# A change to a kernel

A Trainium2 kernel in raw Bass. Each change is traced through the code before it is run; then its result is given, and at the end why.

## The inputs

From the reference program:

~~~python
D_MODEL = 1024
BATCH = 1
SEQ = 1024
DEPTH = 1
ROPE_THETA = 10000.0
EPS = 1e-6
Q_BLOCK = 128
MLA_HEADS = 4
MLA_Q_RANK = 256
MLA_KV_RANK = 256
MLA_NOPE_DIM = 128
MLA_ROPE_DIM = 64
MLA_V_DIM = 128
DIFF_HEADS = 4
DIFF_QK_DIM = 64
DIFF_V_DIM = 2 * DIFF_QK_DIM
MIX_WIDTH = MLA_HEADS * MLA_V_DIM + DIFF_HEADS * DIFF_V_DIM
IN_SPLITS = (MLA_Q_RANK, MLA_KV_RANK, MLA_ROPE_DIM,
             DIFF_HEADS * 2 * DIFF_QK_DIM, DIFF_HEADS * 2 * DIFF_QK_DIM, DIFF_HEADS * DIFF_V_DIM)
IN_COLS = sum(IN_SPLITS)
N_GROUPS = 4
EXPERTS_PER_GROUP = 8
N_EXPERTS = N_GROUPS * EXPERTS_PER_GROUP
TOP_K = 2
D_EXPERT = 512
MOE_BLOCK = 128
CHUNK = 64
N_MIXERS = 2
CONV_WIDTH = 3
N_HEADS = 16
HEAD_DIM = D_MODEL // N_HEADS
LEFT_CHUNKS = 8
BAND = (LEFT_CHUNKS + 1) * CHUNK
MAX_REL_DIST = 256
N_REL = 2 * MAX_REL_DIST + 1
D_FF = (((8 * D_MODEL + 2) // 3 + 255) // 256) * 256
N_CONV_LAYERS = (DEPTH + N_MIXERS - 1) // N_MIXERS
N_ATTN_LAYERS = DEPTH // N_MIXERS
N_ADA = 6
def setup_inputs(seed=0):
    out = dict(first_inputs(seed))
    for name, value in second_inputs(seed + 1).items():
        if name != "x":
            out[name + "_2"] = value
    return out
def setup_inputs(seed=0):
    import zlib
    import numpy as np
    out = dict(_drawn_inputs(seed))
    spreads = {}
    factors = {'norm1_g': 8.0,
     'q_a_norm_g': 8.0,
     'w_q_up': 2.856,
     'kv_a_norm_g': 8.0,
     'lambda_q1': 8.0,
     'lambda_k1': 2.744,
     'lambda_q2': 200.0,
     'lambda_k2': 2.971,
     'subln_g': 8.0,
     'norm2_g': 4.373,
     'b_router_group': 8.0,
     'b_router_expert': 8.0,
     'norm_gains_2': 3.707}
    for name, (base, spread) in spreads.items():
        noise = np.random.default_rng([zlib.crc32(name.encode()), seed]).standard_normal(out[name].shape)
        drawn = base * np.exp(spread * noise) if base else spread * noise
        out[name] = __import__('jax').numpy.asarray(drawn.astype(out[name].dtype))
    for name, factor in factors.items():
        out[name] = (out[name] * factor).astype(out[name].dtype)
    return out
~~~

## The kernel

This version passes the check below. Parts that the changes do not touch are left out, as marked.

~~~python
from contextlib import ExitStack
import numpy as np
import concourse.bass as bass
from concourse import mybir
ALU = mybir.AluOpType
ACT = mybir.ActivationFunctionType
F32 = mybir.dt.float32
F32R = mybir.dt.float32r
U32 = mybir.dt.uint32
AX_X = mybir.AxisListType.X
ds = bass.ds
P = 128
T = 1024
D = 1024
NT = T // P
KD = D // P
HALF = 512
EPS = 1e-6
QR, KVR, NOPE, ROPE, VD = 256, 256, 128, 64, 128
# ... lines 20 to 42 left out
def sems(nc, g, names):
    made = [nc.alloc_semaphore(n) for n in names.split()]
    g.sems += made
    return made
def sum_columns(pe, out, acc, ones):
# ... lines 48 to 50 left out
def sum_rows(pe, out, acc, ones):
# ... lines 52 to 55 left out
def load_piece(eng, job, k, row, done):
    w, b, cond, section, at = job
# ... lines 58 to 62 left out
def add_piece(dve, job, k, row, acc, step):
    cond = job[2]
    if k == 0:
        o = dve.tensor_scalar(acc, row, cond[:, 0:1], None, ALU.mult)
    elif k < KD:
        o = dve.scalar_tensor_tensor(out=acc, in0=row, scalar=cond[:, k:k + 1], in1=acc, op0=ALU.mult, op1=ALU.add)
    else:
        o = dve.tensor_tensor(acc[0:1, :], acc[0:1, :], row[0:1, :], ALU.add)
    o.then_inc(step, 1)
PIECE = KD + 1
# ... lines 73 to 75 left out
def three_passes(pe, out, stat, mov, start, stop):
    for n, (i, j) in enumerate(((0, 0), (1, 0), (0, 1))):
        o = pe.matmul(out, stat[i], mov[j], start=start and n == 0, stop=stop and n == 2)
    return o
# ... lines 80 to 87 left out
def diff_attention(nc, g, a, h_t, h_at):
# ... lines 89 to 94 left out
    with ExitStack() as ctx:
# ... lines 96 to 110 left out
        x_in = (x_in0, x_in1, x_in2, x_in3, x_in4, x_in5, x_in6, x_in7)
        sec_in = (sec_in0, sec_in1, sec_in2, sec_in3, sec_in4, sec_in5, sec_in6, sec_in7)
        def sb(name, shape, dt=F32):
            return ctx.enter_context(nc.sbuf_tensor("ad_" + name, shape, dt))
# ... lines 115 to 118 left out
        raw, rot = [spare[:, j, :] for j in range(3)], spare[:, 3, :]
# ... lines 120 to 123 left out
        qt = [[x[:, j, :] for j in range(2)] for x in (even, odd)]
        kt = [[x[:, 2 + j, :] for j in range(2)] for x in (even, odd)]
# ... lines 126 to 138 left out
        ps = ctx.enter_context(nc.psum_tensor("ad_ps", [P, 2, T], F32))
        ptr = ctx.enter_context(nc.psum_tensor("ad_ptr", [P, NT, P], F32))
        po = ctx.enter_context(nc.psum_tensor("ad_po", [P, HALF], F32))
        pj = ctx.enter_context(nc.psum_tensor("ad_pj", [P, HALF], F32))
# ... lines 143 to 151 left out
        acc = nc.alloc_sbuf_tensor_at("m_acc", [P, 2, D], F32, offset=e0_at)
# ... lines 153 to 168 left out
        for j, group in enumerate(col_rows):
            at = 0
            for name, _, n in group:
                g.col[name] = g.vcol[:, j, at:at + n]
                at += n
# ... lines 174 to 176 left out
        halves = (slice(0, HALF), slice(HALF, T))
        def quad(s):
# ... lines 179 to 184 stand in the diff
            else:
                eng.wait_ge(proj, 2 * (c - LAT) + 2)
        with nc.Block(no_gpsimd_drain=True) as block:
# ... lines 188 to 196 left out
            def _(sp):
                def load(c):
                    if c >= 2:
                        sp.wait_ge(w_low, 2 * (c - 2) + 2)
                    c0 = 4 * P if c < LAT else col0[(c - LAT) % 3] + ((c - LAT) // 3) * P
# ... lines 202 to 221 left out
                for j, group in enumerate(col_rows):
                    at = 0
# ... lines 224 to 259 left out
            def _(pe):
# ... lines 261 to 275 left out
                def section(i):
                    pe.wait_ge(part, KD * (i + 1))
                    sum_columns(pe, pcol[:, i * KD:(i + 1) * KD], acc[:, i, :], g.ones).then_inc(pcol_done, 1)
                def latents():
# ... lines 280 to 282 left out
                    for k in range(KD):
                        pe.wait_ge(lw_low, k + 1)
                        pe.wait_ge(h_low, k + 1)
                        for c in range(4):
                            for hf in range(2):
                                to = (ps[:, c, halves[hf]] if c < 2 else pss[:, halves[hf]] if c == 2 else (pj, po)[hf][:])
# ... lines 289 to 292 left out
                def shared_latent():
                    pe.wait_ge(lat_raw, 1)
                    for hf in range(2):
                        for k in range(KD):
                            if hf == 0 and k % 4 == 0:
                                pe.wait_ge(w_low, k // 4 + 1)
                            o = three_passes(pe, ps[0:ROPE, 0, halves[hf]], [v[:, k, 0:ROPE] for v in w], [v[:, k, halves[hf]] for v in h_t],
# ... lines 300 to 303 left out
                            pe.wait_ge(lat_raw, 3)
                            sum_squares(0)
# ... lines 306 to 317 stand in the diff
                            between()
                    o.then_inc(proj, 1)
# ... lines 320 to 393 left out
            def _(act):
                def w_leading(c, p):
# ... lines 396 to 404 left out
                    part, m = slice(4 * p, 4 * p + 4), width(c)
                    act.activation(w[0][:, part, 0:m], raw_w[:, c % 2, part, 0:m], ACT.Copy).then_inc(w_high, 1)
# ... lines 407 to 413 left out
                def evict(c, hf):
                    n, j = c // 3, c % 3
                    act.wait_ge(proj, 2 * c + hf + 1)
                    if n and j < 2:
# ... lines 418 to 424 stand in the diff
                        act.wait_ge(lat_out, 32)
                    act.activation((qt, kt)[j][n % 2][0], raw[j], ACT.Copy).then_inc(qk_high, 1)
# ... lines 427 to 552 left out
            def _(dve):
# ... lines 554 to 558 left out
                def w_rest_part(c, p):
                    if c >= CHUNKS:
                        return
                    part, m = slice(4 * p, 4 * p + 4), width(c)
# ... lines 563 to 770 left out
def mla_attention(nc, g, a, finished, jobs):
    scale = float(QH) ** -0.5
    STEPS = HEADS * NT
    FIRST = (("pe", 0), ("pe", 1), ("q", 0), ("q", 1), ("v", 0), ("v", 1), ("k", 0), ("k", 1))
# ... lines 775 to 783 left out
    place = {job: n for n, job in enumerate(order)}
    def lows(n):
        return sum(1 for job in order[:n] if job[0] in "qkt")
    with ExitStack() as ctx:
# ... lines 788 to 792 left out
        def sb(name, shape, dt=F32):
            return ctx.enter_context(nc.sbuf_tensor("am_" + name, shape, dt))
# ... lines 795 to 797 left out
        acc = sb("macc", [P, D])
        pieces = PIECE * len(jobs)
        w = [sb(f"w{j}", [P, 2, QH + KVH], F32R) for j in range(2)]
        qraw = sb("qraw", [ROPE, T])
        rot = sb("rot", [ROPE, T])
        vraw = sb("vraw", [P, T])
        shared = nc.alloc_sbuf_tensor_at("am_qk0", [P, 4, T], F32R, offset=g.dmix_at)
        qt = [[shared[:, j, :] for j in range(2)], [sb(f"qt{j}", [P, T], F32R) for j in range(2)]]
        kt = [[shared[:, 2 + j, :] for j in range(2)], [sb(f"kt{j}", [P, T], F32R) for j in range(2)]]
# ... lines 807 to 815 left out
        ps = ctx.enter_context(nc.psum_tensor("am_ps", [P, 2, T], F32))
        ptr = ctx.enter_context(nc.psum_tensor("am_ptr", [P, NT, P], F32))
        po = ctx.enter_context(nc.psum_tensor("am_po", [P, HALF], F32))
        pj = ctx.enter_context(nc.psum_tensor("am_pj", [P, HALF], F32))
# ... lines 820 to 825 stand in the diff
            @block.gpsimd
            def _(pool):
                nc.clear_and_free_semaphores(finished)
                for t in range(2):
                    load_piece(pool, jobs[0], t, rows[t], part_in[t])
                for t in range(pieces):
                    i, k = t // PIECE, t % PIECE
                    cond, row = jobs[i][2], rows[t % 2]
                    pool.wait_ge(part_in[t % 2], 16 * (t // 2 + 1))
                    if t:
                        pool.wait_ge(step, t)
# ... lines 837 to 855 left out
            def _(sp):
# ... lines 857 to 877 left out
                for h in range(HEADS):
                    sp.dma_start(g.dmix[:, h, :], g.o_dram[h]).then_inc(g.o_in[h], 16)
# ... lines 880 to 895 stand in the diff
                    pj_free(place["t", h, hf])
                    pe.wait_ge(pj_out, place["v", h, 1] + 1)
                    for n in range(4):
                        o = pe.transpose(pj[:, n * P:(n + 1) * P], vraw[:, hf * HALF + n * P:hf * HALF + (n + 1) * P], g.ident[:])
                    o.then_inc(proj, 1)
                def ahead(job, h):
                    if job is None:
                        return
                    kind, hf = job
                    if kind == "t":
# ... lines 906 to 963 left out
            def _(act):
                def w_leading(n):
                    if n == 0:
                        act.wait_ge(g.mla_in, 32)
                    else:
                        act.wait_ge(w_in, 32 * n)
                        act.wait_ge(proj, place["k", n - 1, 1] + 1)
                    act.activation(w[0][:], raw_w[:], ACT.Copy).then_inc(w_high, 1)
                def evict(kind, n, hf):
                    at = place[kind, n, hf]
                    act.wait_ge(proj, at + 1)
# ... lines 975 to 991 stand in the diff
                        return
                    kind, hf = job
                    n = h if kind == "t" else h + 1
                    if n < HEADS:
                        evict(kind, n, hf)
                def pe_leading(n):
                    act.wait_ge(roped, n + 1)
                    act.activation(qpe[n % 2][0:ROPE, :], qraw[:], ACT.Copy).then_inc(pe_high, 1)
# ... lines 1000 to 1044 left out
            def _(dve):
                def w_rest(n):
                    dve.wait_ge(w_high, n + 1)
                    dve.tensor_tensor(w[1][:], raw_w[:], w[0][:].bitcast(F32), ALU.subtract).then_inc(w_low, 1)
                def rest(kind, n, hf):
                    dve.wait_ge(pj_out, place[kind, n, hf] + 1)
                    if kind == "t":
# ... lines 1052 to 1058 stand in the diff
                    kind, hf = job
                    n = h if kind == "t" else h + 1
                    if n < HEADS:
                        rest(kind, n, hf)
                def by_angles(n):
                    dve.wait_ge(swapped, 32 * (n + 1))
                    dve.tensor_tensor(qraw[:], qraw[:], g.cs[0:ROPE, 0, :], ALU.mult).then_inc(cos_done, 1)
                    dve.tensor_tensor(rot[:], rot[:], g.cs[0:ROPE, 1, :], ALU.mult).then_inc(sin_done, 1)
                def rope_sum(n):
                    dve.wait_ge(cos_done, n + 1)
                    dve.wait_ge(sin_done, n + 1)
                    dve.tensor_tensor(qraw[:], qraw[:], rot[:], ALU.add).then_inc(roped, 1)
# ... lines 1071 to 1125 left out
def attention_out(nc, g, a, mix_b, consts, load_router, w_in, b_in, jobs):
    with ExitStack() as ctx:
# ... lines 1128 to 1133 left out
        row_in, x_in, x_out = (row_in0, row_in1, row_in2), (x_in0, x_in1, x_in2), (x_out0, x_out1, x_out2)
        h_out, part_in, raw_in = (h_out0, h_out1), (part_in0, part_in1), (raw_in0, raw_in1)
        def sb(name, shape, dt=F32):
            return ctx.enter_context(nc.sbuf_tensor("po_" + name, shape, dt))
        wr, br = consts[0:2]
        raw, dmix = g.raw, g.dmix
# ... lines 1140 to 1149 left out
        acc = sb("macc", [P, 2, D])
# ... lines 1151 to 1157 left out
        halves = (slice(0, HALF), slice(HALF, D))
        def bank(n):
            return n if n < 4 else n % 2
# ... lines 1161 to 1476 left out
    def sb(name, shape):
        return where.enter_context(nc.sbuf_tensor("r_" + name, shape, F32, side="right"))
# ... lines 1479 to 1491 left out
        step, ex, prefix, done, gated, spread, table, known, listed, owners, owned = sems(nc, g, "r_step r_ex r_prefix r_done r_gated r_spread r_table r_known r_listed "
                                                                                             "r_owners r_owned")
        def sb(name, shape, dt=F32):
            return ctx.enter_context(nc.sbuf_tensor("r_" + name, shape, dt))
# ... lines 1496 to 1668 left out
def experts(nc, g, a, finished, ahead):
    PIECES, RAW, CUT = 12, E_RAW, 6
    with ExitStack() as ctx:
# ... lines 1672 to 1675 left out
        y_out, got, raw_in, idx_ready = (y_out0, y_out1), g.e_got, g.e_raw_in, g.e_idx_ready
        def sb(name, shape, dt=F32):
            return ctx.enter_context(nc.sbuf_tensor("e_" + name, shape, dt))
        raw, idx, xg = g.e_raw, g.e_idx, g.e_xg
# ... lines 1680 to 1682 left out
        at = sb("at", [P, FE])
# ... lines 1684 to 1688 left out
        py = ctx.enter_context(nc.psum_tensor("e_py", [P, D], F32))
# ... lines 1690 to 1692 left out
        y_rows = g.y_dram.rearrange("(n p) d -> n p d", p=P)
# ... lines 1694 to 1701 left out
        with nc.Block(no_gpsimd_drain=True) as block:
# ... lines 1703 to 1802 left out
            def _(dve):
# ... lines 1804 to 1823 left out
                def step(j, b, r):
# ... lines 1825 to 1856 left out
            def _(act):
# ... lines 1858 to 1877 left out
                def step(j, b):
# ... lines 1879 to 1913 left out
                store_y(2 * m, 0)
                store_y(2 * m + 1, 1)
# ... lines 1916 to 1922 stand in the diff
                 "asked raw_in0 raw_in1 raw_in2 high low used c_out u_done t1 t2 t3 freed y_high y_low halo "
                 "part_in0 part_in1 step sec_ps sec_out")
        (sums, col_out, ab, x_out, rows_in0, rows_in1, rows_in2, rows_in3, first, added, x_sq, x_root, x_inv, normed, n_sq,
         n_root, n_inv, unit_done, turned, full_done, h_high, h_low,
         asked, raw_in0, raw_in1, raw_in2, high, low, used, c_out, u_done, t1, t2, t3, freed, y_high, y_low, halo,
         part_in0, part_in1, step, sec_ps, sec_out) = sems(nc, g, " ".join("s_" + s for s in names.split()))
        raw_in, part_in = (raw_in0, raw_in1, raw_in2), (part_in0, part_in1)
# ... lines 1930 to 1935 stand in the diff
        cc = sb("cc", [P, T])
        full = nc.alloc_sbuf_tensor_at("s_full", [P, 2, HALF], F32, offset=full_at)
        u = sb("u", [P, T + 2])
        t = nc.alloc_sbuf_tensor_at("s_t", [P, 2, T], F32, offset=g.gate_at)
        ss = sb("ss", [P, 6, NT])
        ps = [ctx.enter_context(nc.psum_tensor(f"s_ps{i}", [P, 1, T], F32)) for i in range(3)]
        pm = ctx.enter_context(nc.psum_tensor("s_pm", [P, D], F32))
        pieces = PIECE * len(jobs)
        to = [(g.gate2[:, 0, :], True), (g.mod2[:, 1, 0:KD], False), (g.mod2[:, 1, KD:], False), (g.gate2[:, 1, :], True)]
# ... lines 1945 to 1947 left out
        halves = (slice(0, HALF), slice(HALF, T))
        def unit(n):
# ... lines 1950 to 1955 left out
        with nc.Block(no_gpsimd_drain=True) as block:
            @block.sync
            def _(sp):
                sp.wait_ge(rows_in[0], 32)
                for j, s in enumerate(order):
                    sp.dma_start(raw[:, j], w_v[:, :, s, 0:P]).then_inc(raw_in[j], 16)
# ... lines 1962 to 1964 left out
                with sp.Fori(1, KD) as f:
                    for j, s in enumerate(order):
# ... lines 1967 to 1972 stand in the diff
                for n in range(NT):
                    if n >= 4:
# ... lines 1975 to 1980 left out
                for t in range(2):
                    load_piece(pool, jobs[0], t, parts[:, t, :], part_in[t])
                for t in range(2, pieces):
                    pool.wait_ge(step, t - 1)
                    load_piece(pool, jobs[t // PIECE], t % PIECE, parts[:, t % 2, :], part_in[t % 2])
            @block.tensor
            def _(pe):
# ... lines 1988 to 2006 left out
                def product(f, j, h):
                    pe.wait_ge(low, 3 * f + j + 4)
                    if j == 0:
                        pe.wait_ge(c_out, f + 1)
                    elif j == 1:
# ... lines 2012 to 2014 left out
                    for k in range(KD):
                        o = three_passes(pe, ps[j][:, 0, halves[h]], [x[:, j, k, :] for x in w], [x[:, k, halves[h]] for x in h_t],
                                         k == 0, k == KD - 1)
                    if h == 1:
                        o.then_inc(used, 1)
                def section(i):
# ... lines 2021 to 2027 stand in the diff
                    sum_columns(pe, ps[2][:, 0, i * KD:(i + 1) * KD], parts[:, i, :], g.ones).then_inc(sums, 1)
# ... lines 2029 to 2031 left out
                pe.wait_ge(low, 6)
# ... lines 2033 to 2043 left out
                for j in range(3):
                    for k in range(4, KD):
# ... lines 2046 to 2056 stand in the diff
                def leading(f, j):
                    act.wait_ge(raw_in[j], 16 * f + 16)
                    act.wait_ge(used, 3 * f + j + 1)
                    act.activation(w[0][:, j], raw[:, j], ACT.Copy).then_inc(high, 1)
# ... lines 2061 to 2096 left out
                def section(i):
                    act.wait_ge(sec_ps, i + 1)
                    act.activation(to[i][0], pm[:, 0:(D if to[i][1] else KD)], ACT.Copy).then_inc(sec_out, 1)
# ... lines 2100 to 2130 left out
                scaled(7)
                for c in range(KD, 2 * KD):
# ... lines 2133 to 2139 stand in the diff
            def _(dve):
                dve.sem_inc(low, 3)
# ... lines 2142 to 2145 left out
                def rest(f, j):
                    dve.wait_ge(high, 3 * f + j + 1)
                    dve.tensor_tensor(w[1][:, j], raw[:, j], w[0][:, j].bitcast(F32), ALU.subtract).then_inc(low, 1)
                def add(n):
                    dve.wait_ge(rows_in[n % 4], 32 * (n // 4 + 1))
                    if n == 0:
                        dve.wait_ge(x_in, 16)
# ... lines 2153 to 2166 left out
                def split(c):
                    half, k = c // KD, c % KD
                    dve.wait_ge(full_done, c + 1)
                    dve.tensor_copy(h_t[0][:, k, halves[half]], full[:, c % 2, :]).then_inc(h_high, 1)
                    dve.wait_ge(h_high, c + 1)
                    dve.tensor_tensor(h_t[1][:, k, halves[half]], full[:, c % 2, :], h_t[0][:, k, halves[half]].bitcast(F32),
                                      ALU.subtract).then_inc(h_low, 1)
                def add_part(t):
                    i, k = t // PIECE, t % PIECE
# ... lines 2176 to 2192 stand in the diff
                    dve.scalar_tensor_tensor(out=t[:, 1, :], in0=u[:, 1:T + 1], scalar=cw[:, ds(KD + f, 1)],
                                             in1=t[:, 0, :], op0=ALU.mult, op1=ALU.add).then_inc(t2, 1)
# ... lines 2195 to 2218 stand in the diff
                dve.tensor_copy(g.b_col[:], g.mod2[:, 0, 0:8]).then_inc(ab, 1)
                add(0)
# ... lines 2221 to 2249 left out
                inverse(7)
                for c in range(KD, 2 * KD):
# ... lines 2252 to 2258 stand in the diff
    N1 = N0 + 7 * NS
    NH = NT // 2
    KH = KD // 2
    with ExitStack() as ctx:
        names = ("raw_in0 raw_in1 raw_in2 raw_in3 gain_in gg o_high o_low xr_in0 xr_in1 xr_in2 xr_in3 xs_out0 xs_out1 xs_out2 xs_out3 "
                 "done squared rooted inv scaled added xsq xroot xinv unit_done turned h_done ab "
                 "w_in0 w_in1 high low used b_high b_low t_made silu p1_out u2_done c11_done x_done u3_done c22_done c12_done c21_done "
                 "s_made s11 s12 acted")
        (raw_in0, raw_in1, raw_in2, raw_in3, gain_in, gg, o_high, o_low, xr_in0, xr_in1, xr_in2, xr_in3, xs_out0, xs_out1, xs_out2, xs_out3,
         done, squared, rooted, inv, scaled, added, xsq, xroot, xinv, unit_done, turned, h_done, ab,
         w_in0, w_in1, high, low, used, b_high, b_low, t_made, silu, p1_out, u2_done, c11_done, x_done, u3_done, c22_done, c12_done, c21_done,
         s_made, s11, s12, acted) = sems(nc, g, " ".join("w_" + s for s in names.split()))
# ... lines 2271 to 2273 left out
        raw_in, xr_in, xs_out = (raw_in0, raw_in1, raw_in2, raw_in3), (xr_in0, xr_in1, xr_in2, xr_in3), (xs_out0, xs_out1, xs_out2, xs_out3)
        w_in, a_out, d_in, a_in = (w_in0, w_in1), (a_out0, a_out1), (d_in0, d_in1), (a_in0, a_in1, a_in2, a_in3)
        def at(name, shape, offset, dt=F32):
            return nc.alloc_sbuf_tensor_at("w_" + name, shape, dt, offset=offset)
        o_at = []
        wo = []
        for j in range(2):
            o_at.append(nc.sbuf_base)
            wo.append(ctx.enter_context(nc.sbuf_tensor(f"w_out{j}", [P, KD, D], F32R)))
        e_at = nc.sbuf_base
        term = ctx.enter_context(nc.sbuf_tensor("w_term", [P, D], F32))
        xr01 = ctx.enter_context(nc.sbuf_tensor("w_xr", [P, 2, D], F32))
        unit = ctx.enter_context(nc.sbuf_tensor("w_unit", [P, D], F32))
        ring = [ctx.enter_context(nc.sbuf_tensor(f"w_ring{j}", [P, 7, KH, P], F32R)) for j in range(2)]
# ... lines 2288 to 2293 stand in the diff
        gr = g.gate2[:, 0, :]
        h = at("h", [P, KD, T], y_at[0])
        of = [at(f"o_full{j}", [P, KD, D], o_at[j]) for j in range(2)]
# ... lines 2297 to 2302 left out
        B11, B21 = pair_of(y_t[1], lo_half), pair_of(y_t[1], hi_half)
# ... lines 2304 to 2312 left out
        a_t = [[y_t[1][:, 4 + c, lo_half] for c in range(4)], [y_t[1][:, 4 + c, hi_half] for c in range(4)]]
# ... lines 2314 to 2317 left out
        rows = at("rows", [P, NT, D], y_at[0])
        ps = ctx.enter_context(nc.psum_tensor("w_ps", [P, 8, HALF], F32))
        w_up = a["ffn_w_gate_up_2"][0].rearrange("(k p) (s n) -> p s k n", p=P, s=2)
        w_down = a["ffn_w_down_2"][0].rearrange("(f p) n -> f p n", p=P)
# ... lines 2322 to 2327 stand in the diff
            return (7 * b + q) % 8
        def slot(n):
            return (n + 6) % 7
        def operand(n):
            if n < N0 or n >= N1:
                m = n if n < N0 else n - N1
                return raw[:, (m // 4) % 2, m % 2, back if m % 4 >= 2 else front, :]
            i, q = (n - N0) // 7, (n - N0) % 7
            return strassen_operand(i % 2, q)
        def strassen_operand(b, q):
            if q in (0, 1, 6):
                return raw[:, b, q // 6, front if q == 0 else back, :]
            return s_tmp[{3: 0, 2: 1, 4: 2, 5: 3}[q]]
        d_banks = ((2, 4), (4, 6), (6, 8), (0, 2))
# ... lines 2342 to 2352 stand in the diff
                    for u in range(2):
                        sp.dma_start(raw[:, b, u], w_up[:, u, :, ds(f * P, P)]).then_inc(w_in[b], 16)
                sp.wait_ge(o_low, KD)
# ... lines 2356 to 2364 left out
                for s in range(2, 4):
                    sp.wait_ge(low, 4 * (s - 1))
# ... lines 2367 to 2439 left out
            def _(pe):
# ... lines 2441 to 2510 left out
                for hh in range(2):
                    for f in range(KF):
# ... lines 2513 to 2515 left out
                        for m in range(NH):
                            if f == 0:
# ... lines 2518 to 2521 left out
                                elif m >= 2:
                                    pe.wait_ge(acted, KF + m - 1)
                            for c in range(2):
                                o = three_passes(pe, ps[:, d_banks[m][0] + c, :], [v[t % 4][:, m * P:(m + 1) * P] for v in a_t],
                                                 [v[t % 2][:, c * HALF:(c + 1) * HALF] for v in d_w], f == 0, f == KF - 1)
                            if f == KF - 1 and m < NH - 1:
                                o.then_inc(down, 1)
                        o.then_inc(d_used, 1)
# ... lines 2530 to 2537 stand in the diff
                        act.wait_ge(gg, 1)
# ... lines 2539 to 2542 left out
                    act.activation(unit[:].rearrange("p (c n) -> p c n", c=2), tile_ps(n), ACT.Square, accum_out=ss[:, 0, n:n + 1]).then_inc(squared, 1)
                    act.wait_ge(squared, n + 1)
                    act.activation(ss[:, 1, n:n + 1], ss[:, 0, n:n + 1], ACT.Sqrt, bias=g.eps[:], scale=1.0 / D).then_inc(rooted, 1)
                def x_square(n):
# ... lines 2547 to 2549 left out
                    to = tile_ps(n) if n else unit[:].rearrange("p (c n) -> p c n", c=2)
                    act.activation(to, xr[n % 4].rearrange("p (c n) -> p c n", c=2), ACT.Square, accum_out=ss[:, 3, n:n + 1]).then_inc(xsq, 1)
# ... lines 2552 to 2590 left out
                def pair(i, b, r):
# ... lines 2592 to 2597 left out
                    for q in range(2, 6):
                        next_leading(i + 1, 1 - b, q)
# ... lines 2600 to 2605 stand in the diff
                act.wait_ge(w_in[1], 32)
                for n in range(4, 7):
# ... lines 2608 to 2729 left out
                    out_square(1, m)
            @block.vector
# ... lines 2732 to 2738 stand in the diff
                    dve.wait_ge(inv, n + 1)
                    dve.scalar_tensor_tensor(out=term[:].rearrange("p (c n) -> p c n", c=2), in0=tile_ps(n), scalar=ss[:, 2, n:n + 1],
                                             in1=gr.rearrange("p (c n) -> p c n", c=2), op0=ALU.mult, op1=ALU.mult).then_inc(scaled, 1)
                    dve.wait_ge(scaled, n + 1)
                    dve.wait_ge(xr_in[n % 4], 16 * (n // 4 + 1))
                    dve.tensor_tensor(xr[n % 4], xr[n % 4], term[:], ALU.add).then_inc(added, 1)
# ... lines 2745 to 2747 left out
                def rest(n, to, src):
                    dve.wait_ge(high, n + 1)
                    dve.tensor_tensor(ring[1][:, to], src, ring[0][:, to].bitcast(F32), ALU.subtract).then_inc(low, 1)
# ... lines 2751 to 2806 left out
                dve.scalar_tensor_tensor(out=g.a_col[:], in0=g.mod2[:, 1, 8:16], scalar=1.0, in1=g.col["g2"], op0=ALU.add, op1=ALU.mult)
                dve.tensor_copy(g.b_col[:], g.mod2[:, 1, 0:8]).then_inc(ab, 1)
# ... lines 2809 to 2815 stand in the diff
                evict(0)
                evict(1)
# ... lines 2818 to 2935 left out
def build(nc, a, out, stop=None):
    g = Program()
    with ExitStack() as ctx:
        g.sems = []
        def sb(name, shape, dt=F32):
            return ctx.enter_context(nc.sbuf_tensor(name, shape, dt))
        g.ident = sb("ident", [P, P])
        g.ones = sb("ones", [P, P])
# ... lines 2944 to 2962 left out
        g.y_dram = nc.dram_tensor("y_rows", [Y_BLOCKS * P, D], F32, kind="Internal").ap()
        def pair(where, name, chunks):
            return [where.enter_context(nc.sbuf_tensor(f"{name}{j}", [P, chunks, T], F32R)) for j in range(2)]
        first_sections = [(a["w_ada"], a["b_ada"], g.cond[:, 0, :], 2 + n, n) for n in range(4)]
        second_sections = [(a["ada_w_2"], a["ada_b_2"], g.cond[:, 1, :], n, 4 + n) for n in range(6)]
        mixed = ExitStack()
        with ExitStack() as early:
            g.cs = early.enter_context(nc.sbuf_tensor("cos_sin", [P, 2, T], F32, side="right"))
            g.lat, g.lat_at = [], []
            for j in range(2):
                g.lat.append(early.enter_context(nc.sbuf_tensor(f"lat{j}", [P, 4, T], F32R, side="right")))
# ... lines 2974 to 2977 left out
            with ExitStack() as hidden:
                h_t, h_at = [], []
                for j in range(2):
                    h_t.append(hidden.enter_context(nc.sbuf_tensor(f"h1_{j}", [P, KD, T], F32R, side="right")))
                    h_at.append(nc.sbuf_top)
                diff_attention(nc, g, a, h_t, h_at)
            g.mix_a = [mixed.enter_context(nc.sbuf_tensor(f"mix_a{j}", [P, HEADS, T], F32R)) for j in range(2)]
            g.raw = mixed.enter_context(nc.sbuf_tensor("raw_rows", [P, 2, D], F32))
            g.dmix_at = nc.sbuf_base
            g.dmix = mixed.enter_context(nc.sbuf_tensor("dmix", [P, HEADS, T], F32))
            g.raw_in = [nc.alloc_semaphore(f"raw_in{k}") for k in range(2)]
            g.o_in = [nc.alloc_semaphore(f"o_in{h}") for h in range(HEADS)]
# ... lines 2990 to 2993 left out
        with ExitStack() as first:
            g.gate = first.enter_context(nc.sbuf_tensor("gate", [P, 2, D], F32, side="right"))
            g.gate_at = nc.sbuf_top
            mix_b = [mixed.enter_context(nc.sbuf_tensor(f"mix_b{j}", [P, HEADS, T], F32R)) for j in range(2)]
# ... lines 2998 to 3005 left out
            g.gate2 = ctx.enter_context(nc.sbuf_tensor("gate2", [P, 2, D], F32))
            held = ExitStack()
            parts = held.enter_context(nc.sbuf_tensor("section_rows", [P, 2, D], F32))
            fg_at = nc.sbuf_base
            acc = held.enter_context(nc.sbuf_tensor("section_sum", [P, D], F32))
            fg = nc.alloc_sbuf_tensor_at("final_gain", [P, D], F32, offset=fg_at)
            expert_in = ExitStack()
            g.e_raw = expert_in.enter_context(nc.sbuf_tensor("e_raw", [P, E_RAW, 2, FE], F32))
            g.e_idx = [expert_in.enter_context(nc.sbuf_tensor(f"e_idx{b}", [P, 1], U32)) for b in range(2)]
            g.e_xg = [expert_in.enter_context(nc.sbuf_tensor(f"e_xg{b}", [P, D], F32)) for b in range(2)]
            g.e_raw_in = [nc.alloc_semaphore(f"e_raw_in{r}") for r in range(E_RAW)]
            g.e_got = [nc.alloc_semaphore(f"e_got{b}") for b in range(2)]
            g.e_idx_ready = nc.alloc_semaphore("e_idx_ready")
# ... lines 3019 to 3024 left out
            x2_in, acc_in = sems(nc, g, "x2_in column_parts_in")
            def ahead(sp):
                sp.dma_start(g.x[:], g.x_dram.rearrange("(n p) d -> p n d", p=P)).then_inc(x2_in, 16)
                for i in range(2):
                    sp.dma_start(parts[:, i, :], g.acc_dram[4 + i]).then_inc(acc_in, 16)
                sp.dma_start(fg[:], a["final_norm_g"].partition_broadcast(P)).then_inc(acc_in, 16)
            with expert_in:
                experts(nc, g, a, finished, ahead)
            h_t, h_at = [], []
            for j in range(2):
                h_at.append(nc.sbuf_base)
                h_t.append(hidden.enter_context(nc.sbuf_tensor(f"h2_{j}", [P, KD, T], F32R)))
            room = nc.alloc_sbuf_tensor_at("h2_room", [P, KD, T], F32, offset=h_at[1])
            with x2:
                x_at = nc.sbuf_top
                y_rows = x2.enter_context(nc.sbuf_tensor("y_pairs", [P, 4, 2, D], F32, side="right"))
# ... lines 3041 to 3049 stand in the diff
    ang = inv.astype(np.float32)[:, None] * np.arange(T, dtype=np.float32)[None, :]
# ... lines 3051 to 3084 left out
~~~

## The check

Each version is built for the chip and then run in the instruction-level simulator with its race detector on. The run must end, and the outputs must be finite and agree with the reference within bounds. A version can fail by a data race, a semaphore race, a deadlock, NaN or inf, wrong values, a read of memory that it has not written, or a refusal by the build. The simulator fills memory that was never written with NaN and refuses most reads of bytes that still belong to an earlier tile. The race detector takes semaphore waits and drains, with what follows from them, as order. Queue order serves between TensorE's matmuls and transposes, except in the row-tile case below; on another engine it does not order a compute instruction's write after an earlier compute instruction's read, whatever the distance. It also counts as data races, when nothing orders them, two engines on one PSUM bank and 32-partition quadrant, reads included; two matmuls from different row tiles of one tiling mode into one bank and quadrant; and two Pool instructions in which different Q7 cores both read or both write the same 16 partitions, the cores being counted from each operand's start partition. A wait on an engine's compute instruction covers its earlier compute instructions. Most reads of SBUF or PSUM bytes last written under another tensor's name are refused, padding included.

## Change 1, to the kernel above

~~~diff
--- before.py
+++ after.py
@@ -179,6 +179,8 @@
             return slice((s % 4) * P, (s % 4 + 1) * P)
         def width(c):
             return ROPE if c == LAT - 1 else P
+        def projected(c, hf):
+            return (po if c < 3 and hf else pj)[:]
         def chunk_done(eng, c):
             if c < LAT:
                 eng.wait_ge(kproj, 1)
@@ -306,12 +308,14 @@
                     o.then_inc(kproj, 1)
                     sum_squares(1)
                 def project(c, hf, between=None):
-                    if 2 * c + hf:
+                    if c >= 3:
                         pe.wait_ge(pj_out, 2 * c + hf)
+                    elif c:
+                        pe.wait_ge(pj_out, 2 * c + hf - 1)
                     for k in range(KD):
                         if hf == 0 and k % 4 == 0:
                             pe.wait_ge(w_low, 2 * (LAT + c) + k // 4 + 1)
-                        o = three_passes(pe, pj[:], [x[:, k, :] for x in w], [x[:, k, halves[hf]] for x in h_t], k == 0, k == KD - 1)
+                        o = three_passes(pe, projected(c, hf), [x[:, k, :] for x in w], [x[:, k, halves[hf]] for x in h_t], k == 0, k == KD - 1)
                         if hf == 1 and k == 3:
                             o.then_inc(w_used, 1)
                         if k == 3 and between is not None:
@@ -418,7 +422,7 @@
                         act.wait_ge(qk_ready, 2 * (n - 1) + j + 1)
                     if n and j == 2:
                         act.wait_ge(vturned, n)
-                    act.activation(raw[j][:, halves[hf]], pj[:], ACT.Copy).then_inc(pj_out, 1)
+                    act.activation(raw[j][:, halves[hf]], projected(c, hf), ACT.Copy).then_inc(pj_out, 1)
                 def qk_leading(n, j):
                     act.wait_ge(roped, 2 * n + j + 1)
                     if n == 1:
@@ -820,6 +824,8 @@
         halves = (slice(0, HALF), slice(HALF, T))
         first_col = {"pe": NOPE, "q": 0, "k": QH, "v": QH + NOPE}
         latent = {"pe": 0, "q": 0, "k": 2, "v": 2}
+        def bank(n):
+            return (po if n < len(FIRST) and n % 2 else pj)[:]
         def quad(s):
             return slice((s % 4) * P, (s % 4 + 1) * P)
         with nc.Block(no_gpsimd_drain=True) as block:
@@ -880,16 +886,17 @@
             @block.tensor
             def _(pe):
                 def pj_free(n):
-                    if n:
-                        pe.wait_ge(pj_out, n)
-                        if lows(n):
-                            pe.wait_ge(pj_low, lows(n))
+                    before = n - 1 if n < len(FIRST) else n
+                    if before > 0:
+                        pe.wait_ge(pj_out, before)
+                        if lows(before):
+                            pe.wait_ge(pj_low, lows(before))
                 def project(kind, n, hf):
                     pj_free(place[kind, n, hf])
                     pe.wait_ge(w_low, n + 1)
                     m, c0 = (ROPE if kind == "pe" else P), first_col[kind]
                     for k in range(2):
-                        o = three_passes(pe, pj[0:m, :], [x[:, k, c0:c0 + m] for x in w],
+                        o = three_passes(pe, bank(place[kind, n, hf])[0:m, :], [x[:, k, c0:c0 + m] for x in w],
                                          [x[:, latent[kind] + k, halves[hf]] for x in g.lat], k == 0, k == 1)
                     o.then_inc(proj, 1)
                 def turn_v(h, hf):
@@ -975,17 +982,17 @@
                     if kind == "pe":
                         if n:
                             act.wait_ge(pe_low, n)
-                        to, src = qraw[:, halves[hf]], pj[0:ROPE, :]
+                        to, src = qraw[:, halves[hf]], bank(at)[0:ROPE, :]
                     elif kind == "v":
                         if n:
                             act.wait_ge(proj, place["t", n - 1, 1] + 1)
-                        to, src = vraw[:, halves[hf]], pj[:]
+                        to, src = vraw[:, halves[hf]], bank(at)
                     elif kind == "t":
                         if n:
                             act.wait_ge(pv_low, 2 * n)
                         to, src = v[0][:, 4 * hf:4 * hf + 4, :].rearrange("p n d -> p (n d)"), pj[:]
                     else:
-                        to, src = (qt if kind == "q" else kt)[n % 2][0][:, halves[hf]], pj[:]
+                        to, src = (qt if kind == "q" else kt)[n % 2][0][:, halves[hf]], bank(at)
                     act.activation(to, src, ACT.Copy).then_inc(pj_out, 1)
                 def ahead(job, h):
                     if job is None:
@@ -1052,7 +1059,7 @@
                         to = [x[:, 4 * hf:4 * hf + 4, :].rearrange("p n d -> p (n d)") for x in v]
                     else:
                         to = [x[:, halves[hf]] for x in (qt if kind == "q" else kt)[n % 2]]
-                    dve.tensor_tensor(to[1], pj[:], to[0].bitcast(F32), ALU.subtract).then_inc(pj_low, 1)
+                    dve.tensor_tensor(to[1], bank(place[kind, n, hf]), to[0].bitcast(F32), ALU.subtract).then_inc(pj_low, 1)
                 def ahead(job, h):
                     if job is None or job[0] not in "qkt":
                         return
@@ -1916,7 +1923,7 @@
                 for b in range(2):
                     act.wait_ge(y_out[b], 16 * m + 32)
                     act.sem_inc(all_done, 1)
-def combine_conv(nc, g, a, x_in, acc_in, parts, acc, fg, h_t, room, y_t, y, jobs):
+def combine_conv(nc, g, a, x_in, acc_in, parts, acc, fg, h_t, room, y_t, y, o_in, jobs):
     with ExitStack() as ctx:
         names = ("sums col_out ab x_out rows_in0 rows_in1 rows_in2 rows_in3 first added x_sq x_root x_inv normed n_sq n_root n_inv "
                  "unit_done turned full_done h_high h_low "
@@ -1930,6 +1937,8 @@
         rows_in = (rows_in0, rows_in1, rows_in2, rows_in3)
         def sb(name, shape, dt=F32):
             return ctx.enter_context(nc.sbuf_tensor("s_" + name, shape, dt))
+        accs = (acc, sb("macc", [P, D]))
+        o_early_at = nc.sbuf_base
         raw = sb("raw", [P, 3, KD, P])
         w = [sb(f"w{j}", [P, 3, KD, P], F32R) for j in range(2)]
         full_at = nc.sbuf_base
@@ -1967,6 +1976,9 @@
                         sp.wait_ge(low, 3 * f + j + 1)
                         sp.sem_inc(asked, 1)
                         sp.dma_start(raw[:, j], w_v[:, :, s, ds(f * P, P)]).then_inc(raw_in[j], 16)
+                for k in range(3):
+                    sp.wait_ge(low, 3 * KD + k + 1)
+                    sp.dma_start(raw[:, k].rearrange("p k q -> p (k q)"), a["conv_w_out_2"][0][k * P:(k + 1) * P, :]).then_inc(o_in[k], 16)
                 sp.wait_ge(x_out, 16 * NT)
             @block.gpsimd
             def _(pool):
@@ -2021,7 +2033,7 @@
                     pe.wait_ge(step, PIECE * (i + 1))
                     if i:
                         pe.wait_ge(sec_out, i)
-                    (sum_rows if to[i][1] else sum_columns)(pe, pm, acc, g.ones).then_inc(sec_ps, 1)
+                    (sum_rows if to[i][1] else sum_columns)(pe, pm, accs[i % 2], g.ones).then_inc(sec_ps, 1)
                 pe.sem_inc(used, 3)
                 pe.wait_ge(acc_in, 48)
                 for i in range(2):
@@ -2046,11 +2058,12 @@
                         first_product(1, j, k)
                 for f in range(1, KD):
                     for j in range(3):
-                        if j == 1 and f % 2 == 0:
+                        if (f, j) in ((3, 1), (5, 1), (7, 1)):
                             section(f // 2 - 1)
+                        if (f, j) == (7, 2):
+                            section(3)
                         product(f, j, 0)
                         product(f, j, 1)
-                section(3)
             @block.scalar
             def _(act):
                 act.sem_inc(c_out, 1)
@@ -2133,7 +2146,7 @@
                     affine(c)
                 for f in range(KD):
                     chunk(f, f == KD - 1)
-                    if f and f % 2 == 0:
+                    if f in (3, 5, 7):
                         section(f // 2 - 1)
                 section(3)
             @block.vector
@@ -2176,17 +2189,19 @@
                     dve.wait_ge(part_in[t % 2], 16 * (t // 2 + 1))
                     if t:
                         dve.wait_ge(step, t)
-                    if k == 0 and i:
-                        dve.wait_ge(sec_ps, i)
-                    add_piece(dve, jobs[i], k, parts[:, t % 2, :], acc[:], step)
+                    if k == 0 and i >= 2:
+                        dve.wait_ge(sec_ps, i - 1)
+                    add_piece(dve, jobs[i], k, parts[:, t % 2, :], accs[i % 2][:], step)
                 def chunk(f, last):
-                    part = PIECE * (f // 2) + 4 * (f % 2)
+                    def part(t):
+                        if not last:
+                            add_part(5 * f + t)
                     dve.wait_ge(c_out, f + 2)
                     if not last:
                         rest(f + 1, 0)
                     dve.wait_ge(used, 3 * f + 5)
                     dve.tensor_tensor(u[:, 2:], cc[:], ps[1][:, 0, :], ALU.mult).then_inc(u_done, 1)
-                    add_part(part)
+                    part(0)
                     dve.wait_ge(u_done, f + 2)
                     dve.tensor_scalar(t[:, 0, :], u[:, 0:T], cw[:, ds(f, 1)], None, ALU.mult).then_inc(t1, 1)
                     dve.wait_ge(t1, f + 1)
@@ -2195,24 +2210,25 @@
                     dve.wait_ge(t2, f + 1)
                     dve.scalar_tensor_tensor(out=t[:, 0, :], in0=u[:, 2:T + 2], scalar=cw[:, ds(2 * KD + f, 1)],
                                              in1=t[:, 1, :], op0=ALU.mult, op1=ALU.add).then_inc(t3, 1)
-                    add_part(part + 1)
+                    part(1)
                     dve.wait_ge(t3, f + 1)
                     if not last:
                         rest(f + 1, 1)
                     dve.wait_ge(used, 3 * f + 6)
                     dve.tensor_tensor(t[:, 1, :], t[:, 0, :], ps[2][:, 0, :], ALU.mult).then_inc(freed, 1)
-                    if f % 2:
-                        add_part(part + 2)
+                    part(2)
                     dve.wait_ge(freed, f + 2)
                     if not last:
                         rest(f + 1, 2)
                     if f == 0:
                         dve.wait_ge(x_out, 16 * NT)
                     dve.tensor_copy(y_t[0][:, ds(f, 1), :], t[:, 1:2, :]).then_inc(y_high, 1)
-                    add_part(part + 2 + f % 2)
+                    part(3)
                     dve.wait_ge(y_high, f + 1)
                     dve.tensor_tensor(y_t[1][:, ds(f, 1), :], t[:, 1:2, :], y_t[0][:, ds(f, 1), :].bitcast(F32), ALU.subtract).then_inc(y_low, 1)
-                    add_part(part + 3 + f % 2)
+                    part(4)
+                    if f == KD - 2:
+                        part(5)
                     dve.wait_ge(y_low, f + 1)
                 dve.wait_ge(col_out, 1)
                 dve.scalar_tensor_tensor(out=g.a_col[:], in0=g.mod2[:, 0, 8:16], scalar=1.0, in1=g.col["g0"], op0=ALU.add, op1=ALU.mult)
@@ -2252,7 +2268,8 @@
                     split(c)
                 for f in range(KD):
                     chunk(f, f == KD - 1)
-def conv_out_ffn(nc, g, a, y_t, y_at, out):
+    return o_early_at
+def conv_out_ffn(nc, g, a, y_t, y_at, o_in, o_early_at, out):
     NC = 2
     NS = KF - NC
     N0 = 4 * NC
@@ -2288,6 +2305,7 @@
         raw_at = nc.sbuf_base
         raw = ctx.enter_context(nc.sbuf_tensor("w_raw", [P, 2, 2, KD, P], F32))
         o_raw = at("o_raw", [P, 4, D], raw_at)
+        o_early = at("o_early", [P, 3, D], o_early_at)
         ss = ctx.enter_context(nc.sbuf_tensor("w_ss", [P, 12, NT], F32))
         act_rows = at("act", [P, 2, T], g.gate_at)
         xr = [xr01[:, 0, :], xr01[:, 1, :], act_rows[:, 0, :], act_rows[:, 1, :]]
@@ -2322,6 +2340,8 @@
         w_out = a["conv_w_out_2"][0]
         out_rows = out[0].rearrange("(n p) d -> p n d", p=P)
         x_v = g.x_dram.rearrange("(n p) d -> n p d", p=P)
+        def out_raw(k):
+            return o_early[:, k, :] if k < 3 else o_raw[:, (k - 3) % 4, :]
         def tile_ps(n):
             return ps[:, 2 * (n % 3):2 * (n % 3) + 2, :]
         def bank(b, q):
@@ -2342,11 +2362,11 @@
         with nc.Block(no_gpsimd_drain=True) as block:
             @block.sync
             def _(sp):
-                sp.dma_start(unit[:], a["norm_gains_2"][0, 1].partition_broadcast(P)).then_inc(gain_in, 16)
-                for k in range(KD):
-                    if k >= 4:
+                for k in range(3, KD):
+                    if k >= 7:
                         sp.wait_ge(o_low, k - 3)
-                    sp.dma_start(o_raw[:, k % 4, :], w_out[k * P:(k + 1) * P, :]).then_inc(raw_in[k % 4], 16)
+                    sp.dma_start(o_raw[:, (k - 3) % 4, :], w_out[k * P:(k + 1) * P, :]).then_inc(raw_in[(k - 3) % 4], 16)
+                sp.dma_start(term[:], a["norm_gains_2"][0, 1].partition_broadcast(P)).then_inc(gain_in, 16)
                 for n in range(4):
                     sp.dma_start(xr[n], x_v[n]).then_inc(xr_in[n], 16)
                 def load_pair(s, f, b):
@@ -2530,8 +2550,11 @@
             @block.scalar
             def _(act):
                 def out_high(k):
-                    act.wait_ge(raw_in[k % 4], 16 * (k // 4 + 1))
-                    act.activation(wo[0][:, k, :], o_raw[:, k % 4, :], ACT.Copy).then_inc(o_high, 1)
+                    if k < 3:
+                        act.wait_ge(o_in[k], 16)
+                    else:
+                        act.wait_ge(raw_in[(k - 3) % 4], 16 * ((k - 3) // 4 + 1))
+                    act.activation(wo[0][:, k, :], out_raw(k), ACT.Copy).then_inc(o_high, 1)
                 def square(n):
                     act.wait_ge(done, n + 1)
                     if n == 0:
@@ -2600,6 +2623,7 @@
                     silu_second(i)
                 for k in range(KD):
                     out_high(k)
+                act.wait_ge(o_low, 3)
                 act.wait_ge(w_in[0], 32)
                 for n in range(4):
                     leading(n, slot(n), operand(n))
@@ -2732,7 +2756,7 @@
             def _(dve):
                 def out_low(k):
                     dve.wait_ge(o_high, k + 1)
-                    dve.tensor_tensor(wo[1][:, k, :], o_raw[:, k % 4, :], wo[0][:, k, :].bitcast(F32), ALU.subtract).then_inc(o_low, 1)
+                    dve.tensor_tensor(wo[1][:, k, :], out_raw(k), wo[0][:, k, :].bitcast(F32), ALU.subtract).then_inc(o_low, 1)
                 def evict(n):
                     dve.wait_ge(rooted, n + 1)
                     dve.reciprocal(ss[:, 2, n:n + 1], ss[:, 1, n:n + 1]).then_inc(inv, 1)
@@ -2809,7 +2833,7 @@
                 for k in range(KD):
                     out_low(k)
                 dve.wait_ge(gain_in, 16)
-                dve.tensor_tensor(gr, gr, unit[:], ALU.mult).then_inc(gg, 1)
+                dve.tensor_tensor(gr, gr, term[:], ALU.mult).then_inc(gg, 1)
                 dve.wait_ge(gg, 1)
                 for n in range(7):
                     rest(n, slot(n), operand(n))
@@ -3041,9 +3065,10 @@
                 y_at = (x_at, nc.sbuf_top)
                 y_t = [nc.alloc_sbuf_tensor_at(f"y2_{j}", [P, KD, T], F32R, offset=y_at[j]) for j in range(2)]
                 with hidden:
-                    combine_conv(nc, g, a, x2_in, acc_in, parts, acc, fg, h_t, room, y_t, y_rows, second_sections[2:6])
+                    o_in = sems(nc, g, "out_w_in0 out_w_in1 out_w_in2")
+                    o_early_at = combine_conv(nc, g, a, x2_in, acc_in, parts, acc, fg, h_t, room, y_t, y_rows, o_in, second_sections[2:6])
                 held.close()
-                conv_out_ffn(nc, g, a, y_t, y_at, out)
+                conv_out_ffn(nc, g, a, y_t, y_at, o_in, o_early_at, out)
 def constants():
     half = ROPE // 2
     inv = np.float32(10000.0) ** (-np.arange(0, ROPE, 2, dtype=np.float32) / np.float32(ROPE))
~~~

### Trace

1. The hunks, in order.
- `projected`: in `diff_attention`, jobs with c < 3 and hf = 1 use bank `po`, the rest `pj`.
- `project`: waits `pj_out` 2c+hf−1 for c = 1, 2, nothing for c = 0, and 2c+hf from c = 3.
- Scalar `evict` reads `projected(c, hf)`.
- `bank(n)` in `mla_attention`: `po` for odd n < 8.
- `pj_free` waits one job less for n < 8; `project` writes `bank`.
- Scalar `evict` and Vector `rest` read `bank`.
- `combine_conv` gains `o_in`, a new `s_macc` [P, D], and `o_early_at`.
- Sync: three DMAs of `conv_w_out_2` rows into `raw[:, k]`, waiting on `low`, raising `o_in[k]`.
- TensorE `section` reads `accs[i % 2]` and moves to (3,1), (5,1), (7,1), (7,2); Scalar sections move to f = 3, 5, 7.
- Vector pieces: 5f+t, `sec_ps` wait i−1.
- `conv_out_ffn`: new name `w_o_early`, `out_raw`, loads from k = 3, gain into `term`, `o_low` wait, reads through `out_raw`.
- `build` allocates `o_in` and passes `o_early_at`.

2. `diff_attention`, with job n = 2c+hf. Banks for n = 0..5 are pj, po, pj, po, pj, po. Is a bank overwritten before its copy ends? n = 2 waits `pj_out` ≥ 1 (copy of n = 0, pj). n = 3 waits 2 (n = 1, po). n = 5 waits 4 (n = 3, po). n = 6 waits 6, covering both banks. n = 1 waits for nothing, and `latents` wrote `po` through `(pj, po)[hf]`. The `lat_raw` waits in `shared_latent` precede it, but the increments of `lat_raw` are left out, so the order against that copy is not settled. The later TensorE use of `po` is also left out.

3. `mla_attention`, taking jobs 0..7 as `FIRST` (the line building `order` is left out). Jobs n and n−2 share a bank.
- n = 2 (q0, pj): `pj_out` ≥ 1, the copy of pe0.
- n = 4 (v0, pj): before = 3, `pj_out` ≥ 3, lows(3) = 1, so the Vector subtract of q0 is done.
- n = 5 (v1, po): `pj_out` ≥ 4, lows(4) = 2 covers q1.
- n = 7 (k1, po): `pj_out` ≥ 6 covers v1, which has no subtract.
- n = 8: before = 8, lows(8) = 4, everything earlier is covered.

Among these jobs, Scalar and Vector meet on one bank only through `dve.wait_ge(pj_out, place + 1)` and the chain through `proj`. `po` is [P, 512] fp32, one bank, a legal matmul target, and each group begins with `start` at k = 0. No conflict appears in the printed lines.

4. Pieces in `combine_conv`: 4 jobs × 9 = 36. f = 0 issues 0..4, f = 3 issues 15..19, f = 6 issues 30..34 and `part(5)` = 35, f = 7 none. The run is contiguous, so `step` reaches 36. Piece 9 first writes `macc` with `tensor_scalar` over all partitions before section 1 reads it at `step` ≥ 18. Piece 18 overwrites `acc` after `sec_ps` ≥ 1, the read by section 0. Piece 27 overwrites `macc` after `sec_ps` ≥ 2. Both write-after-read pairs are closed by that wait.

5. Can the moved sections deadlock?
- Piece 18 is `part(3)` of chunk 3, behind `used` ≥ 15, which is product (3,2); section 0 sits before (3,1) and needs only `step` ≥ 9, reached in chunk 1.
- Piece 27 is `part(2)` of chunk 5, behind `used` ≥ 21; section 1 was issued earlier and needs `step` ≥ 18 and `sec_out` ≥ 1, given after Scalar chunk 3.
- Section 2 at (7,1) needs `step` ≥ 27 (chunk 5) and `sec_out` ≥ 2.
- Section 3 at (7,2) needs `step` ≥ 36, at the end of Vector chunk 6, which depends on product (6,2) only, and `sec_out` ≥ 3, given after Scalar `chunk(7, True)`.

The body of that Scalar chunk is left out; the printed lines show no cycle.

6. The new DMAs into `raw`. `low` starts at 3 and `rest(f, j)` brings it to 3f+j+4, which matches `product`'s wait: `rest(7, k)` gives 25+k. The new wait is 3·8+k+1 = 25, 26, 27. `rest` itself waits on `high`, so the Scalar read of `raw[:, k]` is finished too. The destination is [128, 1024] fp32, the same shape and dtype as the source rows. Each DMA has its own semaphore, waited at 16. The writes are ordered.

7. Space and overlap. `macc` adds 4 KiB and the total cannot be formed. From the end of `gate2`, counting printed allocations only: `parts` 8, `acc` 4, `h_t` 64, `macc` 4, so `raw` spans 80 to 92 KiB. In `conv_out_ffn`: `wo` 64, `term` 4, `xr01` 8, `unit` 4, so `ring[0]` spans 80 to 94 KiB and lies over `o_early`. Does `leading` overwrite rows still being read? `act.wait_ge(o_low, 3)` stands before the first `leading` and covers `out_low(0..2)`; the Scalar reads precede those through `o_high`. That overlap is guarded.

8. Remaining loads. k = 3..6 fill `o_raw` slots 0..3. k = 7 reuses slot 0 after `o_low` ≥ 4, the subtract of k = 3. `out_high(7)` waits `raw_in[0]` ≥ 32, the second DMA on it. The gain lands in `term`, is read after `gain_in` ≥ 16, and `dve.wait_ge(gg, 1)` precedes the first `evict` that rewrites `term`. The removed wait at k ≥ 4 guarded slot reuse, which now starts at k = 7. All of these hold.

9. Who writes `o_early` under its own name? The bytes at `o_early_at` are written by `sp.dma_start(raw[:, k].rearrange(...), ...)`, where `raw = sb("raw", ...)` is the tensor `s_raw`. They are read through `o_early = at("o_early", [P, 3, D], o_early_at)`, a separate tensor `w_o_early`. Its only appearance is in `out_raw(k)`, and both uses are inputs: `act.activation(wo[0][:, k, :], out_raw(k), ACT.Copy)` and the subtract in `out_low`. The tensor is new, so no line outside the diff can write it. `o_raw` differs: it is loaded under the name it is read by. `out_high(0)` waits `o_in[0]` ≥ 16, so the values are right and the order holds, but the last writer's name is `s_raw`. The check refuses most reads of bytes last written under another tensor's name, and this is one.

10. Weighing. Among the unsettled places are `po` at job 1 in step 2 and the Scalar chunk in step 5. They would be met earlier, but they rest on lines left out and are only possible. The read in step 9 happens on every schedule, at `out_high(0)` in `conv_out_ffn`. The forecast is a refused read of `w_o_early`, whose bytes were written as `s_raw`.

Verdict before the run: it reads memory that it has not written, or goes out of bounds (chance of passing: 10 in 100).

### Result

The version read memory that it had not written, or went out of bounds.

~~~text
RuntimeError: Attempt to read data for sbuf tensor w_o_early_11220 (id: 192) accessed memory that's potentially conflicting with
  - s_raw (line 1939, 
~~~

## Trying a fix

Step 9 found this fault. The message's `w_o_early_11220` (id 192) is the alias read through `out_raw`, and `s_raw` is the name under which the early row DMAs wrote those bytes. Line 1939 is the `return` in `combine_conv`'s `sb`; the message is cut after it. One alias must serve writer and readers.

~~~diff
--- before.py
+++ after.py
@@ -1941,4 +1941,5 @@
         o_early_at = nc.sbuf_base
         raw = sb("raw", [P, 3, KD, P])
+        o_early = nc.alloc_sbuf_tensor_at("s_o_early", [P, 3, D], F32, offset=o_early_at)
         w = [sb(f"w{j}", [P, 3, KD, P], F32R) for j in range(2)]
         full_at = nc.sbuf_base
@@ -1979,5 +1980,5 @@
                 for k in range(3):
                     sp.wait_ge(low, 3 * KD + k + 1)
-                    sp.dma_start(raw[:, k].rearrange("p k q -> p (k q)"), a["conv_w_out_2"][0][k * P:(k + 1) * P, :]).then_inc(o_in[k], 16)
+                    sp.dma_start(o_early[:, k, :], a["conv_w_out_2"][0][k * P:(k + 1) * P, :]).then_inc(o_in[k], 16)
                 sp.wait_ge(x_out, 16 * NT)
             @block.gpsimd
@@ -2269,6 +2270,6 @@
                 for f in range(KD):
                     chunk(f, f == KD - 1)
-    return o_early_at
-def conv_out_ffn(nc, g, a, y_t, y_at, o_in, o_early_at, out):
+    return o_early
+def conv_out_ffn(nc, g, a, y_t, y_at, o_in, o_early, out):
     NC = 2
     NS = KF - NC
@@ -2306,5 +2307,4 @@
         raw = ctx.enter_context(nc.sbuf_tensor("w_raw", [P, 2, 2, KD, P], F32))
         o_raw = at("o_raw", [P, 4, D], raw_at)
-        o_early = at("o_early", [P, 3, D], o_early_at)
         ss = ctx.enter_context(nc.sbuf_tensor("w_ss", [P, 12, NT], F32))
         act_rows = at("act", [P, 2, T], g.gate_at)
@@ -3067,7 +3067,7 @@
                 with hidden:
                     o_in = sems(nc, g, "out_w_in0 out_w_in1 out_w_in2")
-                    o_early_at = combine_conv(nc, g, a, x2_in, acc_in, parts, acc, fg, h_t, room, y_t, y_rows, o_in, second_sections[2:6])
+                    o_early = combine_conv(nc, g, a, x2_in, acc_in, parts, acc, fg, h_t, room, y_t, y_rows, o_in, second_sections[2:6])
                 held.close()
-                conv_out_ffn(nc, g, a, y_t, y_at, o_in, o_early_at, out)
+                conv_out_ffn(nc, g, a, y_t, y_at, o_in, o_early, out)
 def constants():
     half = ROPE // 2
~~~

The three DMAs now write all 12 KiB per partition of `s_o_early`, and `out_raw` reads that same tensor, so writer and reader share a name. Addresses, space and waits are unchanged; overlapping aliases such as `fg` over `acc` already exist. The failed run reached this read, so earlier deadlocks are unlikely. A race that the refusal hid, over `ring[0]`, remains the main risk. A pass is likely. Chance of passing: 83 in 100.

The patched version passed the check.

The pass confirms that one shared alias satisfies the check, and that no race or wrong value lay behind the refusal there; the patched version was not run on a chip. The patch changes names only: addresses, transfers and waits stay, so it quiets the check while the program does the same as before. The early loads and the moved sections are kept.

## Why change 1 failed

The deciding rule comes from the check: most reads of bytes last written under another tensor's name are refused, even where the bytes and the order are right. Before the change these rows were loaded into `o_raw` and read as `o_raw`, so one name served both.

By the code, only the checker objects: `act.wait_ge(o_in[k], 16)` orders the read after the load of those same bytes. No version was run on a chip.

The trace in hindsight. Step 9 decided it, and its reading holds. Steps 2, 3 and 5 rested on left-out lines (the `lat_raw` increments, the building of `order`, the Scalar `chunk` body), and step 7 summed printed allocations only. The word "only" in step 5 is too narrow: Vector chunk 6 also waits on `c_out`, `high` and `part_in`, though its printed waits on `used` reach no further than product (6,2). The patched version keeps all of those lines and passes, so in the simulator the use of `po` at job 1 is ordered, the moved sections do not deadlock, `macc` fits, and no race appears between `ring` and the early rows.

To carry over. Where tensors share bytes, check for each read that the last write of those bytes, by a DMA or an engine, went through the same tensor's name; the same offset is not enough.
